# A four-layer network of gated attention blocks over 512 tokens

A Trainium2 kernel in Tile, and a series of changes to it. Each change is traced through the code, then its result is given.

The kernel runs `layer1` twice and `layer2` twice, keeping activations feature-major in rotating SBUF slots `s{i}`. Each projection loads its weight chunks by DMA, splits them into high and low parts (`wh`, `wl`) on the scalar and vector engines, and accumulates matmuls in PSUM, whose tiles carry the tags `a` and `z`. Attention and output work is written as generators: `self.unit` queues them, and each `round` advances the active ones and starts at most one waiting unit, so their instructions interleave with the projections. Reads and writes are ordered by tile dependencies in the order in which the code traces them, and a tag with several buffers reuses one only after its earlier tile's last access. In `layer2` the seven-block bias tables live in two equal parts of the `reg` tile, `self.bias[0]` and `self.bias[1]`, called halves here, which are refilled from DRAM by head.

## The inputs

The reference program's inputs, by name, type and shape:

~~~text
x: float32 [1, 512, 1024]
meta: float32 [16, 1024]
norm_g: float32 [2, 1024]
w_in: float32 [2, 1024, 6408]
attn_q_norm_g: float32 [2, 64]
attn_k_norm_g: float32 [2, 64]
attn_sink: float32 [2, 16]
mlstm_conv_w: float32 [2, 4, 1024]
mlstm_conv_b: float32 [2, 1024]
mlstm_b_i: float32 [2, 4]
mlstm_b_f: float32 [2, 4]
mlstm_out_norm_g: float32 [2, 1024]
w_out: float32 [2, 2048, 1024]
mem_2: float32 [1, 256, 1024]
g_norm_2: float32 [2, 1024]
w_in_2: float32 [2, 1024, 13312]
diff_lambda_2: float32 [2, 4, 64]
w_mem_kv_2: float32 [2, 1024, 1024]
g_mem_2: float32 [2, 1024]
w_br_diff_2: float32 [2, 1024, 1024]
w_br_dil_2: float32 [2, 512, 1024]
w_br_mem_2: float32 [2, 512, 1024]
w_out_2: float32 [2, 1024, 1024]
rel_bias_2: float32 [32, 20]
g_final_2: float32 [1024]
~~~

## The kernel

This version passes the check below. Parts that the changes do not touch are left out, as marked.

~~~python
import math
from collections import deque
from contextlib import ExitStack
import numpy as np
import concourse.bacc as bacc
import concourse.bass as bass
import concourse.tile as tile
from concourse import bass_utils, mybir
F32 = mybir.dt.float32
F32R = mybir.dt.float32r
AF = mybir.ActivationFunctionType
ALU = mybir.AluOpType
AX = mybir.AxisListType
EPS = 1e-6
NEG = -1e30
LOW = -3e38
L1 = 528
HB = 264
QS = [0, 112, 224, 336, 400]
QU = [(0, 112), (0, 112), (0, 112), (0, 112), (48, 128)]
WS = [0, 0, 96, 208, 288]
MV = [0, 1, 2, 2, 3]
T0 = [0, 16, 144, 272, 400]
NK = [16, 128, 128, 128, 128]
NSLOT = 70
FULL = [(0, 512)]
HALVES = [(0, HB), (HB, L1)]
SEQ1 = [(16, L1)]
COL = {}
_n = 0
for _l in range(2):
    for _name, _w in (("g", 8), ("qg", 1), ("kg", 1), ("cw", 32), ("cb", 8), ("og", 8), ("sink", 16), ("bi", 4), ("bf", 4), ("g2", 8), ("gm", 8), ("lam", 256)):
        COL[_name, _l] = _n
        _n += _w
COL["gf", 0] = _n
NCOL = _n + 8
def tiles4(t):
    return t.rearrange("p (i a) -> p i a", i=4)
def turned(t):
    return tiles4(t)[:, :, ::-1]
class Kernel:
    def __init__(self, nc, tc, d, es):
        self.nc, self.tc, self.d = nc, tc, d
        pool = lambda name, **kw: es.enter_context(tc.tile_pool(name=name, bufs=1, **kw))
        self.dp = pool("dp", space=bass.MemoryType.DRAM)
        self.cp = pool("cp")
        self.wp = pool("wp")
        self.sp = pool("sp")
        self.tp = pool("tp")
        self.pp = pool("pp", space=bass.MemoryType.PSUM)
        self.n = 0
        self.idle = deque(range(NSLOT))
        self.held = {}
        self.low = NSLOT
        self.posts, self.waiting, self.active = [], deque(), []
        self.width = 9
    def uid(self, s):
        self.n += 1
        return f"{s}_{self.n}"
    def slot(self, dt=F32, shape=None):
        i = self.idle.popleft()
        t = self.sp.tile(shape or [128, L1], dt, name=self.uid("s"), tag=f"s{i}")
        self.held[id(t)] = (i, t)
        self.low = min(self.low, len(self.idle))
        return t
    def rslot(self, shape=None):
        return self.slot(F32R, shape)
    def pair(self, shape=None):
        return self.rslot(shape), self.rslot(shape)
    def release(self, *ts):
        for t in ts:
            if isinstance(t, (tuple, list)):
                self.release(*t)
            else:
                self.idle.append(self.held.pop(id(t))[0])
    def small(self, shape, tag, dt=F32, bufs=2):
        return self.tp.tile(shape, dt, name=self.uid("t"), tag=tag, bufs=bufs)
    def a(self, shape=None):
        return self.pp.tile(shape or [128, 512], F32, name=self.uid("a"), tag="a", bufs=4)
    def z(self):
        return self.pp.tile([128, 2, 512], F32, name=self.uid("z"), tag="z", bufs=2)
    def col(self, key, l, i=0, n=1):
        c = COL[key, l] + i
        return self.cols[:, c : c + n]
    def post(self, gen):
        self.posts.append(gen)
        self.advance(self.posts, [gen])
    def unit(self, gen):
        self.waiting.append(gen)
        return gen
    def advance(self, group, gens):
        for g in gens:
            try:
                next(g)
            except StopIteration:
                group.remove(g)
    def round(self):
        self.advance(self.active, list(self.active))
        if self.waiting and len(self.active) < self.width:
            g = self.waiting.popleft()
            self.active.append(g)
            self.advance(self.active, [g])
    def step(self, rounds=1):
        self.advance(self.posts, list(self.posts))
        for _ in range(rounds):
            self.round()
    def drain(self, gens=None):
        if gens is None:
            while self.posts:
                self.advance(self.posts, list(self.posts))
            return
        while any(g in self.active or g in self.waiting for g in gens):
            self.round()
    def mm(self, out, lhsT, rhs, start, stop):
        self.nc.tensor.matmul(out, lhsT, rhs, start=start, stop=stop)
    def split(self, src, hi, lo, scale=None):
        nc = self.nc
        if scale is None:
            nc.scalar.copy(hi, src)
            nc.vector.tensor_tensor(lo, src, hi.bitcast(F32), ALU.subtract)
        else:
            nc.scalar.mul(hi, src, scale)
            nc.vector.scalar_tensor_tensor(lo, src, scale, hi.bitcast(F32), ALU.mult, ALU.subtract)
    def weights(self, src):
        w = lambda tag, dt: self.wp.tile([128, 1024], dt, name=self.uid(tag), tag=tag, bufs=2 if tag == "wr" else 3)
        raw = w("wr", F32)
        self.nc.sync.dma_start(raw, src)
        hi, lo = w("wh", F32R), w("wl", F32R)
        self.split(raw, hi, lo)
        return hi, lo
    def dense(self, outs, chunks, xs, halves, ks=None):
        ks = ks or range(8 * len(chunks))
        ws = [self.weights(c) if isinstance(c, bass.AP) else c for c in chunks]
        seq = [(k, 0, p) for k in ks for p in range(2)] + [(k, 1, 0) for k in ks]
        for i, (k, pw, px) in enumerate(seq):
            w = ws[k // 8][pw][:, (k % 8) * 128 : (k % 8) * 128 + 128]
            for o, (a, b) in zip(outs, halves):
                self.mm(o, w, xs[k][px][:, a:b], i == 0, i == len(seq) - 1)
    def dense_tok(self, chunks, xs, nt, vh, vl, rc):
        ws = [self.weights(c) for c in chunks]
        ps = self.z().rearrange("p a (b c) -> p (a b) c", b=2)
        seq = [(k, 0, p) for k in range(8) for p in range(2)] + [(k, 1, 0) for k in range(8)]
        for i in range(nt):
            for n, (k, pw, px) in enumerate(seq):
                w = ws[k // 4][pw][:, (k % 4) * 256 : (k % 4) * 256 + 256]
                self.mm(ps[:, i], xs[k][px][:, 128 * i : 128 * i + 128], w, n == 0, n == len(seq) - 1)
            self.split(ps[:, i], vh[i // 2][:, i % 2], vl[i // 2][:, i % 2], rc[:, i : i + 1])
    def rms_rows(self, r, acc, T, halves, n):
        nc = self.nc
        hi, lo = self.pair()
        self.split(acc[:, :T], hi[:, :T], lo[:, :T])
        for a, b in halves:
            ps = self.a()
            self.mm(ps[:, : b - a], self.ones, hi[:, a:b], True, False)
            self.mm(ps[:, : b - a], self.ones, lo[:, a:b], False, True)
            nc.scalar.activation(r[:, a:b], ps[:, : b - a], AF.Ln, bias=self.eps, scale=1.0 / n)
        nc.scalar.activation(r[:, :T], r[:, :T], AF.Exp, scale=-0.5)
        self.release(hi, lo)
    def columns(self, r, rc, n):
        ps = self.a([128, 4, 128])
        for i in range(n):
            self.nc.tensor.transpose(ps[:, i], r[:, 128 * i : 128 * i + 128], self.ident)
        self.nc.vector.tensor_copy(rc[:, :n], ps[:, :n, 0])
    def sumsq(self, st, m, x, T):
        nc = self.nc
        if m == 0:
            st["acc"] = self.slot()
            nc.gpsimd.tensor_tensor(st["acc"][:, :T], x[:, :T], x[:, :T], ALU.mult)
        else:
            sq = self.slot()
            nc.gpsimd.tensor_tensor(sq[:, :T], x[:, :T], x[:, :T], ALU.mult)
            nc.gpsimd.tensor_tensor(st["acc"][:, :T], st["acc"][:, :T], sq[:, :T], ALU.add)
            self.release(sq)
    def layer_input(self, st, m, x, T, g):
        hi, lo = self.pair()
        self.split(x[:, :T], hi[:, :T], lo[:, :T], g)
        st["xs"].append((hi, lo))
        self.sumsq(st, m, x, T)
    def keep(self, name, m, x, T):
        if m == 0:
            self.res = self.dp.tile([8, 128, L1], F32, name=self.uid(name), tag=name)
        self.nc.sync.dma_start(self.res[m, :, :T], x[:, :T])
    def silu2(self, z, T):
        nc = self.nc
        th = self.slot()
        nc.scalar.activation(th[:, :T], z[:, :T], AF.Tanh, scale=0.5)
        nc.vector.scalar_tensor_tensor(z[:, :T], th[:, :T], 1.0, z[:, :T], ALU.add, ALU.mult)
        self.release(th)
    def constants(self):
        nc, d = self.nc, self.d
        def load(name, shape):
            t = self.cp.tile(shape, F32, name=name, tag=name)
            nc.sync.dma_start(t, d[name])
            return t
# ... lines 195 to 199 left out
        self.eps = self.cp.tile([128, 1], F32, name="eps", tag="eps")
        nc.vector.memset(self.eps, EPS)
        self.ones = self.cp.tile([128, 128], F32R, name="ones", tag="ones")
        nc.vector.memset(self.ones.bitcast(F32), 1.0)
        self.ones32 = self.cp.tile([128, 128], F32, name="ones32", tag="ones32")
        nc.vector.memset(self.ones32, 1.0)
        self.consts = {}
        for name in ("bd64", "rot"):
            t = self.slot()
            nc.sync.dma_start(t[:, :128], d[name])
            self.consts[name] = self.cp.tile([128, 128], F32R, name=name + "r", tag=name + "r")
            nc.scalar.copy(self.consts[name], t[:, :128])
            self.release(t)
        reg = self.cp.tile([128, 2304], F32, name="reg1", tag="reg")
# ... lines 214 to 216 left out
    def evac1(self, ps, r):
        z = self.slot()
        self.nc.vector.tensor_tensor(
            z.rearrange("p (a b) -> p a b", a=2), ps[:, :, :HB], r.rearrange("p (a b) -> p a b", a=2), ALU.mult
        )
        return z
    def qknorm(self, z, gcol, scale, out):
# ... lines 224 to 232 left out
        for a, b in HALVES:
            ps = self.a()
            self.mm(ps[:, :HB], self.consts["bd64"], sh[:, a:b], True, False)
            self.mm(ps[:, :HB], self.consts["bd64"], sl[:, a:b], False, True)
            nc.scalar.activation(rs[:, a:b], ps[:, :HB], AF.Ln, bias=self.eps, scale=1.0 / 64)
            pr = self.a()
            self.mm(pr[:, :HB], self.consts["rot"], gh[:, a:b], True, False)
# ... lines 240 to 248 left out
    def a_keys(self, l, z, st):
# ... lines 250 to 254 left out
        for kv in range(2):
            hi, lo = self.pair()
            a, b = (slice(0, 64), slice(64, 128)) if kv == 0 else (slice(64, 128), slice(0, 64))
            self.split(k[a], hi[a], lo[a])
            nc.gpsimd.tensor_copy(hi[b], hi.bitcast(F32)[a])
# ... lines 260 to 278 left out
    def a_queries(self, l, z, qs):
        nc = self.nc
        out = []
        yield from self.qknorm(z, self.col("qg", l), 0.125, out)
        q = out[0]
        for h in range(2):
            t = self.rslot()
            a, b = (slice(0, 64), slice(64, 128)) if h == 0 else (slice(64, 128), slice(0, 64))
            nc.scalar.copy(t[a], q[a])
            nc.vector.tensor_tensor(t[b], q[a], t[a].bitcast(F32), ALU.subtract)
            qs.append(t)
        self.release(q)
# ... lines 291 to 352 left out
    def a_gate(self, g, qs, ya, gates, st, ys):
        for _ in range(4):
            yield
        self.release(qs)
        for y, gt in zip(ya, gates):
            self.nc.vector.scalar_tensor_tensor(y, y, 0.5, gt, ALU.mult, ALU.mult)
            self.release(gt)
            ys.append(y)
        if g % 2:
            self.release(st["k"][g // 2])
        if g == 3:
            self.release(st["v"])
    def m_gates(self, l, z, st):
# ... lines 366 to 405 left out
        C = one([128, 5, 4], "gC")
# ... lines 407 to 483 left out
        def decay(j):
            e, n = self.slot(F32, [128, 4, 128]), NK[j]
            es.append(e)
            for t in range(max(j, 1), 5):
                src = ed if t == j else nm
                nc.scalar.activation(e[:n, t - 1], src[:n, t - 1], AF.Exp, bias=ug[:n, t, j, h : h + 1])
        def scores(j, t0, t1, esrc):
            n, N = NK[j], t1 - t0
            ps = self.a()
            ks = slice(T0[j], T0[j] + n)
            self.mm(ps[:n, :N], kh[:, ks], qh[:, t0:t1], True, False)
            self.mm(ps[:n, :N], kh[:, ks], ql[:, t0:t1], False, False)
            self.mm(ps[:n, :N], kl[:, ks], qh[:, t0:t1], False, True)
            w = self.slot()
            nc.vector.scalar_tensor_tensor(w[:n, :N], ps[:n, :N], sc, esrc, ALU.mult, ALU.mult)
            self.split(w[:n, :N], wh[j][:n, t0 - ws[j] : t1 - ws[j]], wl[j][:n, t0 - ws[j] : t1 - ws[j]])
            self.release(w)
# ... lines 501 to 558 left out
    def layer1(self, l, st, xsrc, nxt):
# ... lines 560 to 565 left out
        def proj():
            ps = self.z()
            self.dense([ps[:, 0, :HB], ps[:, 1, :HB]], [d["w1"][l, next(count)]], xs, HALVES)
            return ps
        def gate():
            z = self.evac1(proj(), r)
            self.silu2(z, L1)
            return z
        def group(l, g, qs, gs):
            yield
            yield
            y = [self.slot(), self.slot()]
            for b in range(5):
                attn.append(self.unit(self.a_block(l, g, b, qs, st, y)))
            attn.append(self.unit(self.a_gate(g, qs, y, gs, st, ya)))
        self.post(self.a_keys(l, self.evac1(proj(), r), st))
        self.step()
# ... lines 583 to 585 left out
        for g in range(4):
            qs, gs = [], []
            for _ in range(2):
                self.post(self.a_queries(l, self.evac1(proj(), r), qs))
                self.step(RA)
            if g == 0:
                self.post(self.m_gates(l, self.evac1(proj(), r), st))
                self.step(RA)
            self.post(group(l, g, qs, gs))
            for _ in range(2):
                gs.append(gate())
                self.step(RA)
        og = self.small([128, 8], "og", bufs=1)
        nc.vector.tensor_scalar(og, self.col("og", l, 0, 8), 0.25, None, ALU.mult)
        ml, yb = [], []
        for h in range(4):
            q, k = [], []
            self.post(self.m_conv(l, proj(), r, h, q))
            self.step(RM)
            self.post(self.m_conv(l, proj(), r, 4 + h, k))
            self.step(RM)
            vz, gs = [], []
            for c in range(2):
                vz.append(self.evac1(proj(), r))
                self.step(RM)
            ml.append(self.unit(self.m_head(l, h, q, k, vz, gs, st, yb)))
            for c in range(2):
                zo = self.evac1(proj(), r)
                nc.scalar.activation(zo, zo, AF.Tanh, scale=0.5)
                self.step(RM)
                zg = gate()
                nc.vector.scalar_tensor_tensor(zo, zo, 1.0, zg, ALU.add, ALU.mult)
                nc.gpsimd.tensor_scalar(zo, zo, og[:, 2 * h + c : 2 * h + c + 1], None, ALU.mult)
                self.release(zg)
                gs.append(zo)
                self.step(RM)
        self.drain()
        self.release(xs, r)
        halves = HALVES if l == 0 else SEQ1
        acc = []
        for part, gens, y in ((0, attn, ya), (1, ml, yb)):
# ... lines 627 to 633 left out
            for m in range(8):
# ... lines 635 to 637 left out
                if part == 0:
                    x = self.slot()
                    nc.sync.dma_start(x, xsrc(m))
                    acc.append(x)
                    self.step(RM)
                for o, (a, b) in zip(outs, halves):
                    if part and l:
                        v = lambda t: t.rearrange("p (a i) -> p i a", i=4)
                        x2 = self.slot()
                        nc.vector.tensor_tensor(x2[:, :512].rearrange("p (i a) -> p i a", i=4), v(acc[m][:, 16:]), v(o), ALU.add)
                        self.release(acc[m])
                        acc[m] = x2
                    else:
                        nc.vector.tensor_tensor(acc[m][:, a:b], acc[m][:, a:b], o, ALU.add)
                if part:
# ... lines 653 to 655 left out
    def tables2(self):
# ... lines 657 to 659 left out
        self.tab = self.dp.tile([20, 1792], F32, name="tab", tag="tab")
# ... lines 661 to 671 left out
    def mem_tiles(self):
        t = [self.slot(F32, [128, 2, 256]) for _ in range(4)]
        for m in range(4):
            self.nc.sync.dma_start(t[m], self.d["mem"][:, 2 * m : 2 * m + 2])
        return t
    def mem_norm(self):
# ... lines 678 to 680 left out
        for m in range(8):
            o = sq if m else acc
            t = mt[m // 2][:, m % 2]
            nc.gpsimd.tensor_tensor(o[:, :256], t, t, ALU.mult)
# ... lines 685 to 687 left out
        self.memr = self.cp.tile([128, 256], F32, name="memr", tag="memr")
        nc.vector.tensor_copy(self.memr, r[:, :256])
        self.memrc = self.cp.tile([128, 2], F32, name="memrc", tag="memrc")
        self.columns(self.memr, self.memrc, 2)
        self.release(mt, acc, sq, r)
    def bias_piece(self, dst, head, d0, nd):
        t = self.tab[head : head + 1, 256 * d0 :]
        self.nc.sync.dma_start(dst, bass.AP(t.tensor, t.offset, [[1, 128], [256, nd], [1, 128]]))
    def tok2(self, n):
        return [[self.rslot([128, 2, 256]) for _ in range(n)] for _ in range(2)]
    def weighted(self, ps, es, nk, vcol):
        n, last = 0, 3 * nk - 1
        parts = []
        for kt in range(nk + 1):
            if kt < nk:
                pt = self.a()
                for i in range(4):
                    self.nc.tensor.transpose(pt[:, 128 * i : 128 * i + 128], es[i][:, 128 * kt : 128 * kt + 128], self.ident)
                parts.append(self.pair([128, 512]))
                self.split(pt, *parts[-1])
            if kt:
                wh, wl = parts[kt - 1]
                for pv, w in ((0, wh), (1, wh), (0, wl)):
                    self.mm(ps, vcol(kt - 1, pv), w, n == 0, n == last)
                    n += 1
                self.release(wh, wl)
            if kt % 2:
                yield
    def biased_max(self, e, ps, bias, i, mx):
        self.nc.vector.tensor_tensor_reduce(
            e, ps, bias[:, 3 - i : 7 - i].rearrange("p a b -> p (a b)"), 1.0, LOW, ALU.add, ALU.max, mx
        )
    def head_bias(self, h):
        if h < 12:
            self.bias_piece(self.bias[h % 2], h, 0, 7)
        if 8 <= h < 12:
            for g in range(2):
                self.bias_piece(self.bias2[h % 2][:, g : g + 1], h + 4 + 4 * g, 3, 1)
    def diff_tile(self, h, i, q, k, lam, ws):
        nc = self.nc
        bias = self.bias[h % 2]
        if i == 0:
            self.head_bias(h + 1)
        mx, den = self.small([128, 2], "dmx", bufs=4), self.small([128, 2], "dden", bufs=4)
        es = [self.slot(F32, [128, 512]) for _ in range(2)]
        for m in range(2):
            ps = self.a()
            ql = q[m][:, 128 * i : 128 * i + 128]
            self.mm(ps, ql, k[m][0][:, :512], True, False)
            self.mm(ps, ql, k[m][1][:, :512], False, True)
            self.biased_max(es[m], ps, bias, i, mx[:, m : m + 1])
        nc.vector.tensor_scalar(mx, mx, -1.0, None, ALU.mult)
        yield
        for m in range(2):
            nc.scalar.activation(es[m], es[m], AF.Exp, bias=mx[:, m : m + 1], accum_out=den[:, m : m + 1])
        nc.vector.reciprocal(den, den)
        nc.vector.tensor_tensor(den[:, 1:], den[:, 1:], lam, ALU.mult)
        nc.vector.tensor_scalar(es[1], es[1], den[:, 1:], None, ALU.mult)
        nc.vector.scalar_tensor_tensor(es[0], es[0], den[:, :1], es[1], ALU.mult, ALU.subtract)
        self.release(es[1])
        ws.append(es[0])
    def diff_out(self, hv, ws, q, k, v, gate, li, ys):
        nc = self.nc
        yield
        self.release(q, k)
        ps = self.a()
        c = slice(128 * hv, 128 * hv + 128)
        yield from self.weighted(ps, ws, 4, lambda kt, pv: v[pv][kt // 2][:, kt % 2, c])
        self.release(ws)
        if hv:
            self.release(v)
        of, sq = self.slot(), self.slot()
        nc.scalar.copy(turned(of[:, :512]), tiles4(ps))
        nc.gpsimd.tensor_tensor(sq[:, :512], of[:, :512], of[:, :512], ALU.mult)
        yield
        self.rms_rows(sq, sq, 512, FULL, 128)
        nc.vector.scalar_tensor_tensor(of[:, :512], of[:, :512], 0.5 * (1.0 - li), sq[:, :512], ALU.mult, ALU.mult)
        nc.vector.tensor_tensor(of[:, :512], of[:, :512], gate[:, :512], ALU.mult)
        self.release(sq, gate)
        ys.append(of)
    def diff_head(self, h, hv, q, k, v, gate, lam, li, ys):
        ws = []
        return [self.unit(self.diff_tile(h, i, q, k, lam, ws)) for i in range(4)] + [
            self.unit(self.diff_out(hv, ws, q, k, v, gate, li, ys))
        ]
    def dil_tile(self, j, i, q, k, s0, s1, s2):
        nc = self.nc
        bias, bias2 = self.bias[j % 2], self.bias2[j % 2]
        if i == 0:
            self.head_bias(9 + j)
        sl = slice(128 * i, 128 * i + 128)
        mx, den = self.small([128, 2], "dmx", bufs=4), self.small([128, 2], "dden", bufs=4)
        s = self.slot(F32, [128, 512])
        if i % 2 == 0:
            s2.append(self.slot(F32, [128, 2, 2, 128]))
        sb = s2[i // 2][:, i % 2]
        ps = self.a()
        for n, (a, b) in enumerate(((0, 0), (1, 0), (0, 1))):
            self.mm(ps, q[0][a][:, sl], k[0][b][:, :512], n == 0, n == 2)
        pb = self.a([128, 2, 2, 128])
        for g in (1, 2):
            for n in range(2):
                self.mm(pb[:, g - 1], q[g][n][:, sl], k[g][i // 2][:, i % 2], n == 0, n == 1)
        self.biased_max(s, ps, bias, i, mx[:, :1])
        nc.scalar.copy(sb, pb[:, :, 1])
        nc.gpsimd.tensor_tensor(sb, sb, bias2, ALU.add)
        nc.vector.tensor_tensor(sb, pb[:, :, 0], sb, ALU.add)
        nc.vector.tensor_reduce(mx[:, 1:], sb, AX.XY, ALU.max)
        nc.vector.tensor_tensor(mx[:, :1], mx[:, :1], mx[:, 1:], ALU.max)
        nc.vector.tensor_scalar(mx[:, :1], mx[:, :1], -1.0, None, ALU.mult)
        yield
        nc.scalar.activation(s, s, AF.Exp, bias=mx[:, :1], accum_out=den[:, :1])
        nc.scalar.activation(sb, sb, AF.Exp, bias=mx[:, :1], accum_out=den[:, 1:])
        nc.vector.tensor_tensor(den[:, :1], den[:, :1], den[:, 1:], ALU.add)
        nc.vector.reciprocal(den[:, :1], den[:, :1])
        nc.vector.tensor_scalar(s, s, den[:, :1], None, ALU.mult)
        nc.vector.tensor_scalar(sb, sb, den[:, :1], None, ALU.mult)
        s0.append(s)
        s1.append(sb)
    def dil_out(self, hv, s0, s1, s2, q, k, v, gate, ys):
        nc = self.nc
        yield
        self.release(q, k)
        c = slice(128 * hv, 128 * hv + 128)
        po = self.a()
        yield from self.weighted(po, s0, 4, lambda kt, pv: v[0][pv][kt // 2][:, kt % 2, c])
        self.release(s0)
        of = self.slot()
        nc.scalar.copy(of[:, :512], po)
        wg = []
        for g in range(2):
            pt = self.a([128, 4, 128])
            for i in range(4):
                nc.tensor.transpose(pt[:, i], s1[i][:, g], self.ident)
            w = [self.rslot([128, 2, 2, 128]) for _ in range(2)]
            for t in range(2):
                self.split(pt[:, 2 * t : 2 * t + 2], w[t][:, :, 0], w[t][:, :, 1])
            wg.append(w)
        self.release(s2)
        yield
        for t in range(2):
            pb = self.a([128, 2, 2, 128])
            for i in range(2):
                n = 0
                for g in range(2):
                    for pv in range(2):
                        self.mm(pb[:, i], v[1 + g][pv][t][:, i, c], wg[g][t][:, i], n == 0, n == 3)
                        n += 1
            ov = of[:, 256 * t : 256 * t + 256].rearrange("p (a b) -> p a b", a=2)
            nc.vector.tensor_tensor(ov, ov, pb[:, :, 0], ALU.add)
            nc.vector.tensor_tensor(ov, ov, pb[:, :, 1], ALU.add)
        self.release(wg)
        if hv:
            self.release(v)
        nc.vector.scalar_tensor_tensor(tiles4(gate[:, :512]), tiles4(gate[:, :512]), 0.5, turned(of[:, :512]), ALU.mult, ALU.mult)
        self.release(of)
        ys.append(gate)
    def dil_head(self, j, hv, q, k, v, gate, ys):
        s0, s1, s2 = [], [], []
        return [self.unit(self.dil_tile(j, i, q, k, s0, s1, s2)) for i in range(4)] + [
            self.unit(self.dil_out(hv, s0, s1, s2, q, k, v, gate, ys))
        ]
    def mem_tile(self, t, q, mk, es, et):
        nc = self.nc
        sc = 128 ** -0.5
        ps = self.a([128, 2, 256])
        for i in range(2):
            sl = slice(256 * t + 128 * i, 256 * t + 128 * i + 128)
            for n, (a, b) in enumerate(((0, 0), (1, 0), (0, 1))):
                self.mm(ps[:, i], q[a][:, sl], mk[:, b], n == 0, n == 2)
        mx, den = self.small([128, 2], "dmx", bufs=4), self.small([128, 2], "dden", bufs=4)
        e = self.slot(F32, [128, 2, 256])
        et.append(e)
        nc.vector.tensor_reduce(mx, ps, AX.X, ALU.max)
        nc.vector.tensor_scalar(mx, mx, -sc, None, ALU.mult)
        for i in range(2):
            nc.scalar.activation(e[:, i], ps[:, i], AF.Exp, bias=mx[:, i : i + 1], scale=sc, accum_out=den[:, i : i + 1])
        yield
        nc.vector.reciprocal(den, den)
        for i in range(2):
            nc.vector.tensor_scalar(e[:, i], e[:, i], den[:, i : i + 1], None, ALU.mult)
            es.append(e[:, i])
    def mem_out(self, h, es, et, q, mk, mv, gate, ys):
        yield
        self.release(q, mk)
        po = self.a()
        c = slice(128 * (h % 2), 128 * (h % 2) + 128)
        yield from self.weighted(po, es, 2, lambda kt, pv: mv[pv][0][:, kt, c])
        self.release(et)
        if h % 2:
            self.release(mv)
        self.nc.vector.scalar_tensor_tensor(gate[:, :512], gate[:, :512], 0.5, po, ALU.mult, ALU.mult)
        ys.append(gate)
    def mem_head(self, h, q, mk, mv, gate, ys):
        es, et = [], []
        return [self.unit(self.mem_tile(t, q, mk[h], es, et)) for t in range(2)] + [
            self.unit(self.mem_out(h, es, et, q, mk[h], mv[h // 2], gate, ys))
        ]
    def mem_kv(self, l):
# ... lines 887 to 907 left out
            mv.append(v)
        self.release(ms)
        return mk, mv
    def layer2(self, l, st, nxt):
        nc, d = self.nc, self.d
        xs = st["xs"]
        r, rc = self.slot(), self.small([128, 4], "rc")
        self.rms_rows(r, st["acc"], 512, FULL, 1024)
        self.release(st["acc"])
        self.columns(r, rc, 4)
        li = 0.8 - 0.6 * math.exp(-0.3 * l)
        lp, lam = self.small([128, 2, 64], "lp", bufs=1), self.small([128, 2], "lam")
        l4 = self.col("lam", l, 0, 256).rearrange("p (a b c) -> p a b c", a=2, b=2)
        nc.vector.tensor_tensor(lp, l4[:, :, 0], l4[:, :, 1], ALU.mult)
        nc.vector.tensor_reduce(lam, lp, AX.X, ALU.add)
        nc.scalar.activation(lam, lam, AF.Exp)
        nc.vector.tensor_scalar(lam[:, :1], lam[:, :1], lam[:, 1:], li, ALU.subtract, ALU.add)
        lam = lam[:, :1]
        self.head_bias(0)
        count = iter(range(999))
        chunk = lambda: d["w2"][l, next(count)]
        half = [None, 0]
        def bank():
            if half[1] == 0:
                half[0] = self.z()
            half[1] ^= 1
            return half[0][:, half[1] ^ 1]
        def proj(scale=None):
            ps = bank()
            self.dense([ps], [chunk()], xs, FULL)
            z = self.slot()
            if scale is None:
                nc.vector.tensor_tensor(z[:, :512], ps, r[:, :512], ALU.mult)
            else:
                nc.vector.scalar_tensor_tensor(z[:, :512], ps, scale, r[:, :512], ALU.mult, ALU.mult)
            return z
        def gate(f):
            z = proj()
            self.silu2(z, 512)
            self.step(f)
            return z
        def two_parts(z, turn=False):
            p = self.pair()
            if turn:
                self.split(turned(z[:, :512]), tiles4(p[0][:, :512]), tiles4(p[1][:, :512]))
            else:
                self.split(z[:, :512], p[0][:, :512], p[1][:, :512])
            self.release(z)
            return p
        def tok():
            v = self.tok2(2)
            self.dense_tok([chunk(), chunk()], xs, 4, *v, rc)
            return v
        sides = ((slice(0, 64), slice(64, 128)), (slice(64, 128), slice(0, 64)))
        ya, yb, da, db = [], [], [], []
        for hp in range(4):
            v = tok()
            self.step(2 * RD)
            for hv in range(2):
                h = 2 * hp + hv
                kz = proj()
                self.step(RD)
                k = []
                for a, b in sides:
# ... lines 972 to 976 left out
                qz = proj(0.125)
                self.step(RD)
                q = []
                for a, b in sides:
# ... lines 981 to 984 left out
                self.release(kz, qz)
                g = gate(RD)
                da += self.diff_head(h, hv, q, k, v, g, lam, li, ya)
        for hp in range(2):
            v = []
            for g in range(3):
                v.append(tok())
                self.step(2 * RL)
            for hv in range(2):
                q, k = [], []
                for g in range(3):
                    kz = proj()
                    self.step(RL)
                    if g == 0:
                        kk = two_parts(kz)
                    else:
                        kk = [self.rslot([128, 2, 256]) for _ in range(2)]
                        for t in range(2):
# ... lines 1003 to 1007 left out
                    q.append(two_parts(proj(128 ** -0.5), True))
                    self.step(RL)
                g = gate(RL)
                db += self.dil_head(2 * hp + hv, hv, q, k, v, g, yb)
        mk, mv = self.mem_kv(l)
        self.step(4)
        for h in range(4):
            q = two_parts(proj())
            self.step(RL)
            g = gate(RL)
            db += self.mem_head(h, q, mk, mv, g, yb)
        acc, mg = [], []
        for part in range(2):
            self.drain((da, db)[part])
            ys = [two_parts(t) for t in (ya, yb)[part]]
            for m in range(8):
                gs = []
                for b in ((0,), (1, 2))[part]:
                    z = proj()
                    nc.scalar.activation(z[:, :512], z[:, :512], AF.Tanh, scale=0.5)
                    gs.append(z)
                    self.step(RL)
                w = [self.weights(d["wb2"][l, m, part])]
                for b, z in enumerate(gs):
                    ps = bank()
                    self.dense([ps], w, ys, FULL, range(8) if part == 0 else range(4 * b, 4 * b + 4))
                    nc.vector.scalar_tensor_tensor(z[:, :512], z[:, :512], 1.0, ps, ALU.add, ALU.mult)
                    if part:
                        nc.gpsimd.tensor_tensor(acc[m][:, :512], acc[m][:, :512], z[:, :512], ALU.add)
                        self.release(z)
                    else:
                        acc.append(z)
                if part:
# ... lines 1041 to 1055 left out
    def run(self):
# ... lines 1057 to 1064 left out
        def nxt0(m, x):
            self.keep("r1", m, x, L1)
            self.layer_input(sts[1], m, x, L1, self.col("g", 1, m))
        def nxt1(m, x):
            self.keep("r2", m, x, 512)
            self.layer_input(sts[2], m, x, 512, self.col("g2", 0, m))
        def nxt2(m, x):
            self.keep("r3", m, x, 512)
            self.layer_input(sts[3], m, x, 512, self.col("g2", 1, m))
            self.release(x)
        last = []
        def nxt3(m, x):
            self.sumsq(sts[4], m, x, 512)
            last.append(x)
        self.layer1(0, sts[0], lambda m: d["x"][:, m], nxt0)
        res = self.res
        self.layer1(1, sts[1], lambda m: res[m], nxt1)
        reg = self.cp.tile([128, 2304], F32, name="reg2", tag="reg")
        self.bias = [reg[:, 896 * i : 896 * i + 896].rearrange("p (a b) -> p a b", a=7) for i in range(2)]
        self.bias2 = [reg[:, 1792 + 256 * i : 2048 + 256 * i].rearrange("p (a b) -> p a b", a=2) for i in range(2)]
        self.tables2()
        self.mem_norm()
        self.layer2(0, sts[2], nxt2)
        self.layer2(1, sts[3], nxt3)
        r = self.slot()
        self.rms_rows(r, sts[4]["acc"], 512, FULL, 1024)
        for m in range(8):
            x = last[m][:, :512]
            nc.vector.scalar_tensor_tensor(x, x, self.col("gf", 0, m), r[:, :512], ALU.mult, ALU.mult)
            nc.sync.dma_start(d["out_0_dram"][:, m], x)
RA, RM, RD, RL = 1, 2, 2, 2
def bucket(rel):
    n = np.abs(rel)
    nf = np.maximum(n, 1).astype(np.float32)
    large = 8 + (np.log(nf / np.float32(8)) / np.float32(math.log(128.0)) * np.float32(8)).astype(np.int32)
    return np.where(rel > 0, 16, 0) + np.where(n < 8, n, np.minimum(large, 15))
def tables():
    f = np.float32
    P = np.arange(128)
    R = np.zeros((128, 128), f)
    for o in (0, 64):
        for i in range(8):
            R[o + 8 + i, o + i] = -1.0
            R[o + i, o + 8 + i] = 1.0
    pos = np.arange(L1, dtype=f)
    inv = (f(500000.0) ** (-np.arange(0, 16, 2, dtype=f) / f(16))).astype(f)
    ang = (pos[None, :] * inv[:, None]).astype(f)
    tab1 = np.zeros((128, 2080), f)
    tab1[:, :L1] = 1.0
# ... lines 1114 to 1129 left out
        ident=np.eye(128, dtype=f),
        bd64=np.kron(np.eye(2), np.ones((64, 64))).astype(f),
        rot=R,
        tab1=tab1,
        cmask=np.where(P[:, None] <= P[None, :], 0.0, NEG).astype(f),
        tri=(P[:, None] <= P[None, :]).astype(f),
        pmask=pmask,
        onehot=(np.arange(32)[:, None, None] == bucket(delta)[None]).astype(f).reshape(32, 1792),
        tmask=tm.reshape(20, 1792),
    )
def tile_cols(w, c0, n=128):
    return w[:, c0 : c0 + n].reshape(8, 128, n).transpose(1, 0, 2).reshape(128, 8 * n)
def tok_cols(w, c0):
    return [w[512 * k : 512 * k + 512, c0 : c0 + 256].reshape(4, 128, 256).transpose(1, 0, 2).reshape(128, 1024) for k in range(2)]
def weights1(w):
    at = lambda c: tile_cols(w, c)
    t = [at(1024), at(1152)]
    for g in range(4):
        t += [at(256 * g), at(256 * g + 128)]
        if g == 0:
            t.append(tile_cols(np.concatenate([w[:, 4352:4360], np.zeros((1024, 120), np.float32)], 1), 0))
        t += [at(1280 + 256 * g), at(1408 + 256 * g)]
    for h in range(4):
        t += [at(2304 + 128 * h), at(2816 + 128 * h), at(3328 + 256 * h), at(3456 + 256 * h)]
        for c in range(2):
            t += [at(4360 + 256 * h + 128 * c), at(5384 + 256 * h + 128 * c)]
    return np.stack(t)
def weights2(w):
    at = lambda c: tile_cols(w, c)
    maps = lambda c, h: tile_cols(np.concatenate([w[:, c + 64 * h : c + 64 * h + 64], w[:, c + 512 + 64 * h : c + 576 + 64 * h]], 1), 0)
    t = []
    for hp in range(4):
        t += tok_cols(w, 2048 + 256 * hp)
        for h in (2 * hp, 2 * hp + 1):
            t += [maps(1024, h), maps(0, h), at(3072 + 128 * h)]
    for hp in range(2):
        for g in range(3):
            t += tok_cols(w, 7168 + 512 * g + 256 * hp)
        for h in (2 * hp, 2 * hp + 1):
            for g in range(3):
                t += [at(5632 + 512 * g + 128 * h), at(4096 + 512 * g + 128 * h)]
            t.append(at(8704 + 128 * h))
    for h in range(4):
        t += [at(9216 + 128 * h), at(9728 + 128 * h)]
    t += [at(10240 + 128 * m) for m in range(8)]
    for m in range(8):
        t += [at(10240 + 1024 * b + 128 * m) for b in (1, 2)]
    return np.stack(t)
def layout(g):
    A = tables()
    two, eight = range(2), range(8)
    fm = lambda x: np.ascontiguousarray(x.T.reshape(8, 128, -1).transpose(1, 0, 2))
    A["x"] = fm(np.concatenate([g["meta"], g["x"][0]], 0))
    A["mem"] = fm(g["mem_2"][0])
# ... lines 1184 to 1193 left out
    def put(key, l, a):
        cols[:, COL[key, l] : COL[key, l] + a.shape[1]] = a
    feat = lambda v: v.reshape(-1, 128).T
    rows = lambda v: np.broadcast_to(v.reshape(1, -1), (128, v.size))
    for l in two:
        put("g", l, feat(g["norm_g"][l]))
        put("qg", l, np.tile(g["attn_q_norm_g"][l], 2)[:, None])
        put("kg", l, np.tile(g["attn_k_norm_g"][l], 2)[:, None])
# ... lines 1202 to 1208 left out
        put("gm", l, feat(g["g_mem_2"][l]))
        put("lam", l, rows(g["diff_lambda_2"][l]))
    put("gf", 0, feat(g["g_final_2"]))
    A["cols"] = cols
    return A
def kernel(**inputs):
    arrays = layout({k: np.asarray(v) for k, v in inputs.items()})
    nc = bacc.Bacc("TRN2", target_bir_lowering=False, num_devices=1)
    d = {n: nc.dram_tensor(n, a.shape, F32, kind="ExternalInput").ap() for n, a in arrays.items()}
    d["out_0_dram"] = nc.dram_tensor("out_0_dram", (128, 8, 512), F32, kind="ExternalOutput").ap()
    with tile.TileContext(nc, schedule_with_timeline_sim=True) as tc:
        with ExitStack() as es:
            Kernel(nc, tc, d, es).run()
    r = bass_utils.run_bass_kernel_spmd(nc, [arrays], core_ids=[0])
    o = r.results[0]["out_0_dram"].reshape(128, 8, 4, 128).transpose(3, 2, 1, 0)
    return np.ascontiguousarray(o.reshape(1, 512, 1024))
~~~

## The check

Each version is built for the chip and then run in the instruction-level simulator with its race detector on. The run must end, and the outputs must be finite and agree with the reference within bounds. A version can fail by a data race (a PSUM bank conflict among them), a semaphore race, a deadlock, NaN or inf, wrong values, a read of memory that it has not written, or a refusal by the build. The simulator fills memory that was never written with NaN and refuses most reads of bytes that still belong to an earlier tile. Tile gives a tile its slot at its first write; tiles of one tag take their slots in the order in which the code first writes them, while other ready work may be reordered; a deadlock over slots is found when the kernel is built.

## Change 1, to the kernel above

~~~diff
--- before.py
+++ after.py
@@ -122,7 +122,7 @@
             nc.scalar.mul(hi, src, scale)
             nc.vector.scalar_tensor_tensor(lo, src, scale, hi.bitcast(F32), ALU.mult, ALU.subtract)
     def weights(self, src):
-        w = lambda tag, dt: self.wp.tile([128, 1024], dt, name=self.uid(tag), tag=tag, bufs=2 if tag == "wr" else 3)
+        w = lambda tag, dt: self.wp.tile([128, 1024], dt, name=self.uid(tag), tag=tag, bufs=2)
         raw = w("wr", F32)
         self.nc.sync.dma_start(raw, src)
         hi, lo = w("wh", F32R), w("wl", F32R)
~~~

The change gives the `wh` and `wl` weight tiles two buffers each instead of three, so that every tag in `weights` has two. Two things are to be checked: whether `dense_tok` and `dense`, when given several chunks, hold at most two `wh`/`wl` pairs at once, and whether the `w` that `layer2` passes to successive `dense` calls is last read before its buffers are reused.

A `weights` tile has 1024 columns. `dense_tok` cuts it into four blocks of 256 and reads `ws[k // 4]` for `k` in `range(8)`, so it uses the two pairs that `tok` gives it with `[chunk(), chunk()]`. `dense` cuts it into eight blocks of 128 and reads `ws[k // 8]`; the eight inputs in `xs` need one chunk, as in `[chunk()]` and `[d["w1"][l, next(count)]]`. Two buffers of `wh` and `wl` hold each of these calls. A later pair waits for the matmuls of an earlier one, which are already traced and take nothing from the later pair, so no circle of slots closes.

In `layer2`, `w = [self.weights(d["wb2"][l, m, part])]` comes after that `m`'s `proj()` calls and steps. Its element is a tuple, so `isinstance(c, bass.AP)` is false and `dense` loads nothing. For `part == 1` the two calls read blocks 0 to 3 and 4 to 7 of that one pair. Between them stand only `bank()` and elementwise work, so the pair's last read is traced before any further `weights` call.

Verdict: it passes the check.

Result: the version passed the check.

## Change 2, on top of change 1

~~~diff
--- before.py
+++ after.py
@@ -1145,10 +1145,9 @@
     at = lambda c: tile_cols(w, c)
     t = [at(1024), at(1152)]
     for g in range(4):
-        t += [at(256 * g), at(256 * g + 128)]
+        t += [at(256 * g), at(256 * g + 128), at(1280 + 256 * g), at(1408 + 256 * g)]
         if g == 0:
             t.append(tile_cols(np.concatenate([w[:, 4352:4360], np.zeros((1024, 120), np.float32)], 1), 0))
-        t += [at(1280 + 256 * g), at(1408 + 256 * g)]
     for h in range(4):
         t += [at(2304 + 128 * h), at(2816 + 128 * h), at(3328 + 256 * h), at(3456 + 256 * h)]
         for c in range(2):
~~~

The change reorders the chunks in `weights1` so that in the first group the chunk built from columns 4352 to 4359 follows the two chunks at 1280 and 1408. Two things are to be checked: whether the chunk order for `g == 0` matches the order in which `layer1` draws chunks with `next(count)`, and whether every chunk of the later groups and heads keeps its index.

`proj()` in `layer1` takes one chunk per call through `d["w1"][l, next(count)]`. For `g == 0` the loop calls it twice for `self.a_queries`, once for `self.m_gates`, then twice through `gate()`. After `t = [at(1024), at(1152)]`, `weights1` now puts the query chunks at indices 2 and 3, columns from 1280 at 4, columns from 1408 at 5, and the 4352 chunk at 6. `m_gates` therefore draws index 4, and the two gates draw 5 and 6.

The Trainium skill's TensorE page gives a matmul as `lhsT.T @ rhs`, so chunk columns become output rows. `m_gates` gets the projection of columns 1280 to 1407 as its gate inputs. The second gate gets eight real rows and 120 zero rows; `silu2` leaves zeros at zero, and `a_gate` multiplies them into `y`.

Group 0 still adds five chunks, so group 1 starts at index 7 and the heads at 19, in unchanged order. The three misplaced chunks remain finite and fully written, and both `layer1` calls compute with them.

Verdict: it gives wrong values.

Result: the version gave wrong values.

~~~text
output 0 (1, 512, 1024): relative error 1.315e+00 (under 2e-2 is asked for); farthest at (0, 319, 108): -75.31050109863281 for 65.30452728271484
~~~

## Change 3, to the kernel above

~~~diff
--- before.py
+++ after.py
@@ -923,7 +923,6 @@
         nc.scalar.activation(lam, lam, AF.Exp)
         nc.vector.tensor_scalar(lam[:, :1], lam[:, :1], lam[:, 1:], li, ALU.subtract, ALU.add)
         lam = lam[:, :1]
-        self.head_bias(0)
         count = iter(range(999))
         chunk = lambda: d["w2"][l, next(count)]
         half = [None, 0]
~~~

The change removes the `self.head_bias(0)` call that `layer2` makes before its projections. Two things are to be checked: whether `self.bias[0]` has been written by the time `diff_tile` for head 0 passes it to `biased_max` in the first `layer2` call, and whether `self.bias[0]` holds head 0's table when the second `layer2` call reads it.

The `cp` pool has `bufs=1`, so `reg2` takes the single `reg` slot that `reg1` held. `self.bias[0]` is its columns 0 to 895 and `self.bias[1]` columns 896 to 1791. In the first `layer2` call, `diff_tile` for head 0 and `i == 0` runs `self.head_bias(h + 1)`, which fills `self.bias[1]` with table 1. `biased_max` then reads `bias[:, 3 - i : 7 - i]` of `self.bias[0]`, columns 384 to 895. The load `head_bias(2)` into that half belongs to head 1's first tile, queued behind head 0's units. The read thus meets bytes with no load under `reg2`, still those of the earlier tile, and the simulator refuses it.

In the dilated heads, `self.head_bias(9 + j)` passes 9 to 12, and `if h < 12` drops 12. The last load into `self.bias[0]` is table 10, so head 0 of the second call would read a written but wrong table. That second fault lies a whole layer later; the read in the first call is met first.

Verdict: it reads memory that it has not written, or goes out of bounds.

Result: the version read memory that it had not written, or went out of bounds.

~~~text
RuntimeError: Attempt to read data for sbuf tensor reg2_13651 (id: 1765) accessed memory that's potentially conflicting with
  - reg1_96 (line 213, 
~~~
